# A change to a kernel

A Trainium2 kernel in raw Bass. Each change is traced through the code before it is run; then its result is given, and at the end why.

## The inputs

From the reference program:

~~~python
D_MODEL = 1024
BATCH = 1
SEQ = 128
DEPTH = 2
DEC_BATCH = 1
DEC_SEQ = 512
PAST_LEN = 128
GRID_W = 64
GLA_HEADS = 4
GLA_DK = 128
GLA_DV = 256
GLA_LOWRANK = 16
GLA_TAU = 16.0
GLA_CHUNK = 64
FNET_GROUPS = 4
FNET_DG = 128
PEER_HEADS = 8
PEER_NKEYS = 128
PEER_DQ = 256
PEER_TOPK = 16
PEER_EXPERTS = PEER_NKEYS * PEER_NKEYS
PEER_BLOCK = 128
ROPE_THETA = 10000.0
EPS = 1e-6
QK_W = GLA_HEADS * GLA_DK
V_W = GLA_HEADS * GLA_DV
F_W = FNET_GROUPS * FNET_DG
IN_W = 2 * QK_W + 2 * V_W + 2 * GLA_LOWRANK + F_W + 2 * D_MODEL
kernel_name = "hybrid_gla_fnet_peer_diffusion_step"
_drawn_inputs = setup_inputs
def setup_inputs(seed: int = 0) -> dict:
    key = jax.random.key(seed)
    ks = jax.random.split(key, 24)
    f32 = jnp.float32
    nrm = lambda k, shape, s: jax.random.normal(k, shape, f32) * s
    D = D_MODEL
    return {
        "x_prompt": nrm(ks[0], (BATCH, SEQ, D), 1.0),
        "x_sample": nrm(ks[1], (DEC_BATCH, DEC_SEQ, D), 1.0),
        "state_gla": nrm(ks[2], (DEC_BATCH, DEPTH, 2, GLA_HEADS, GLA_DK, GLA_DV), 2.0),
        "c": nrm(ks[3], (DEC_BATCH, D), 1.0),
        "c_ctx": nrm(ks[4], (D,), 1.0),
        "w_mod": nrm(ks[5], (DEPTH, D, 6 * D), 0.5 * D ** -0.5),
        "b_mod": nrm(ks[6], (DEPTH, 6 * D), 0.02),
        "norm1": 1.0 + nrm(ks[7], (DEPTH, D), 0.02),
        "w_in": nrm(ks[8], (DEPTH, D, IN_W), D ** -0.5),
        "w_af": nrm(ks[9], (DEPTH, GLA_LOWRANK, QK_W), GLA_LOWRANK ** -0.5),
        "b_af": nrm(ks[10], (DEPTH, QK_W), 0.1),
        "w_ab": nrm(ks[11], (DEPTH, GLA_LOWRANK, QK_W), GLA_LOWRANK ** -0.5),
        "b_ab": nrm(ks[12], (DEPTH, QK_W), 0.1),
        "gla_norm": 1.0 + nrm(ks[13], (DEPTH, V_W), 0.02),
        "w_gla_out": nrm(ks[14], (DEPTH, V_W, D), V_W ** -0.5),
        "w_four_out": nrm(ks[15], (DEPTH, F_W, D), F_W ** -0.5),
        "w_out": nrm(ks[16], (DEPTH, D, D), D ** -0.5),
        "norm2": 1.0 + nrm(ks[17], (DEPTH, D), 0.02),
        "w_query": nrm(ks[18], (DEPTH, D, PEER_HEADS * PEER_DQ), D ** -0.5),
        "sub_keys": nrm(ks[19], (DEPTH, PEER_HEADS, 2, PEER_NKEYS, PEER_DQ // 2), (PEER_DQ // 2) ** -0.5),
        "expert_u": nrm(ks[20], (DEPTH, PEER_EXPERTS, D), D ** -0.5),
        "expert_v": nrm(ks[21], (DEPTH, PEER_EXPERTS, D), 1.0),
        "final_norm": 1.0 + nrm(ks[22], (D,), 0.02),
    }
def setup_inputs(seed=0):
    import zlib
    import numpy as np
    out = dict(_drawn_inputs(seed))
    spreads = {}
    factors = {'state_gla': 2.973, 'gla_norm': 3.782, 'final_norm': 2.822}
    for name, (base, spread) in spreads.items():
        noise = np.random.default_rng([zlib.crc32(name.encode()), seed]).standard_normal(out[name].shape)
        drawn = base * np.exp(spread * noise) if base else spread * noise
        out[name] = __import__('jax').numpy.asarray(drawn.astype(out[name].dtype))
    for name, factor in factors.items():
        out[name] = (out[name] * factor).astype(out[name].dtype)
    return out
~~~

## The kernel

This version passes the check below. Parts that the changes do not touch are left out, as marked.

~~~python
# ... lines 1 to 3 stand in the diff
from concourse import mybir
F32 = mybir.dt.float32
U32 = mybir.dt.uint32
ALU = mybir.AluOpType
ACT = mybir.ActivationFunctionType
AX_X = mybir.AxisListType.X
EXP_LN = "natural_log_exp_and_others"
P = 128
D = 1024
KC = D // P
DEPTH = 2
TP, TS = 128, 512
T = TP + TS
CTX, LAT = 0, 1
N = (TP, TS)
NT = (TP // P, TS // P)
COLS = (slice(0, TP), slice(TP, T))
GRID_W = 64
HEADS, DV = 4, 256
CHUNK = 64
NCH = (TP // CHUNK, TS // CHUNK)
STEPS = (NCH[0], NCH[1] - 1)
LOWRANK = 16
TAU = 16.0
GROUPS = 4
# ... lines 29 to 34 left out
SLOTS = 4
# ... lines 36 to 38 left out
PICKS = PH * TOPK
# ... lines 40 to 60 left out
C_ID, C_IOTA, C_ROT, C_COS, C_SIN = 0, 128, 256, 384, 896
C_MF, C_MB, C_RESET, C_CDSD = 1408, 1536, 1664, 2176
C_W = 2432
WCOLS = 256
SLOT = KC * WCOLS * 4
MODS = 6 * D // WCOLS
MOD_FIRST = 4
# ... lines 68 to 86 left out
MOD_EARLY, MOD_UNDER_CTX, MOD_BEFORE_QUERIES = MODS // 3 - MOD_FIRST, 28, 36
# ... lines 88 to 107 left out
    row, col = tok // GRID_W, tok % GRID_W
# ... lines 109 to 114 left out
    same = (s // CHUNK) == (t // CHUNK)
# ... lines 116 to 129 left out
def weave(*programs):
    waiting = []
    for n, program in enumerate(programs):
        at = next(program, None)
        if at is not None:
            waiting.append((at, n, program))
    while waiting:
        first = min(waiting, key=lambda w: w[:2])
        waiting.remove(first)
        at = next(first[2], None)
        if at is not None:
# ... lines 141 to 151 stand in the diff
def lat_place(p):
    return LAT_AT + LAT_PLACE * p
def query_us(h, j):
# ... lines 155 to 164 left out
def exp_place(u):
    first, pace = unit_piece(u)
# ... lines 167 to 171 left out
    free, before, plan = [(n, None) for n in range(PAIRS)], PAIRS, []
    for p in range(NT[LAT] * PICKS):
        for at, more in JOINED[l]:
# ... lines 175 to 194 left out
LATE_CTX_US = 1195.0
# ... lines 196 to 204 left out
        l, rows, columns = w.shape
# ... lines 206 to 233 left out
def build(nc, x_prompt, x_sample, vectors, w_mod_first, w_mod_turned, cond_rows, w_qk, w_v, w_r, w_lr, w_u, w_zg, w_zf, w_gla_out, w_four_out, w_out,
# ... lines 235 to 239 left out
    def place(name, shape, dt=F32, at=None):
        n = int(np.prod(shape[1:])) * 4
        off = cursor[0] if at is None else at[0]
        t = nc.alloc_sbuf_tensor_at(name, shape, dt, offset=off)
        nxt = (off + n + 31) & ~31
        if at is None:
            cursor[0] = nxt
        else:
            at[0] = nxt
        return t
# ... lines 250 to 254 left out
    one = place("one", [P, 1])
    columns = place("columns", [P, 24 + 80 * DEPTH])
    cols0, cols = columns[:, 0:24], [columns[:, 24 + 80 * l:104 + 80 * l] for l in range(DEPTH)]
# ... lines 258 to 260 left out
    wab = place("wab", [2 * LOWRANK, 2, 2, P])
# ... lines 262 to 268 left out
    zone = slots_at + SLOTS * SLOT
    end = nc.sbuf_usable_end
    slot, raw8, raw4 = [], [], []
    for i in range(SLOTS):
        at = slots_at + i * SLOT
        slot.append(place(f"slot{i}", [P, KC, WCOLS], at=[at]))
        raw8.append(place(f"wraw{i}", [P, KC, P], at=[at]))
        raw4.append(place(f"fraw{i}", [P, GROUPS, P], at=[at]))
    def mix_area(s):
        n, nt, tag = N[s], NT[s], ("ctx", "lat")[s]
# ... lines 279 to 285 stand in the diff
        a.kdT = place(f"kdT_{tag}", [P, 2, n], at=[g[0]])
        a.tmp = place(f"tmp_{tag}", [P, 2, n], at=g)
        a.e2 = place(f"e2_{tag}", [P, 2, n], at=g)
# ... lines 289 to 291 left out
        a.on = place(f"on_{tag}", [P, nt, DV], at=g)
# ... lines 293 to 296 left out
        a.wlr = place(f"wlr_{tag}", [P, KC, 2 * LOWRANK], at=g)
        a.lrT = place(f"lrT_{tag}", [2 * LOWRANK, n], at=g)
# ... lines 299 to 304 stand in the diff
        a.oT = place(f"oT_{tag}", [P, KC, n], at=[zone + o_at])
        a.fourT = place(f"fourT_{tag}", [P, GROUPS, n], at=[zone])
        a.ab = place(f"ab_{tag}", [P, nt, GROUPS, 2, P], at=[zone + 16 * n])
        a.table = place(f"table_{tag}", [P, TABLE_W[s]], at=[zone + 48 * n])
        a.mT = place(f"mT_{tag}", [P, KC, n], at=[zone + 16 * n])
        a.end = zone + area_end
# ... lines 311 to 327 left out
        a.step = place(f"step_{tag}", [P, 2, HH, TOPK], at=at)
# ... lines 329 to 381 left out
    ident = cst[:, C_ID:C_ID + 128]
    rotT = cst[:, C_ROT:C_ROT + 128]
    iota = cst[:, C_IOTA:C_IOTA + 128]
    cos, sin = cst[:, C_COS:C_COS + TS], cst[:, C_SIN:C_SIN + TS]
    mask = [cst[:, C_MF:C_MF + 128].bitcast(U32), cst[:, C_MB:C_MB + 128].bitcast(U32)]
    reset = cst[:, C_RESET:C_RESET + TS]
    cdsd = cst[:, C_CDSD:C_CDSD + 256]
    with ExitStack() as ctx:
        pair = [ctx.enter_context(nc.psum_tensor(f"pair{i}", [P, D], F32)) for i in range(4)]
        ps = [pair[i // 2][:, (i % 2) * 512:(i % 2 + 1) * 512] for i in range(8)]
        def mix_banks(s):
# ... lines 393 to 398 left out
            else:
                b.A, b.B, b.V, b.O = pair[1][:, :], pair[2][:, :], pair[3][:, :], pair[2][:, :]
                b.all = ps[2:8]
# ... lines 402 to 408 stand in the diff
            return ctx.enter_context(nc.semaphore(name))
        s_const, s_tab, s_x, s_cols = sem("const_loaded"), sem("tables_loaded"), sem("x_loaded"), sem("columns_loaded")
        s_slot = [sem(f"slot{i}_loaded") for i in range(SLOTS)]
        s_wlr, s_wab, s_init, s_table = sem("wlr_loaded"), sem("wab_loaded"), sem("states_loaded"), sem("fourier_loaded")
# ... lines 413 to 427 left out
        s_lr, s_lrT = sem("lr_mm"), sem("lr_ready")
        s_qk, s_q, s_k, s_rot = sem("qk_mm"), sem("q_copied"), sem("k_copied"), sem("rot_mm")
        s_gate, s_gx, s_gl, s_ex, s_dec = (sem("gate_mm"), sem("gate_x"), sem("gate_log"), sem("exponents"),
                                           sem("decays_exp"))
        s_vm, s_vc, s_rm, s_re, s_r = sem("v_mm"), sem("v_copied"), sem("r_mm"), sem("r_exp"), sem("r_silu")
        s_scal, s_kdm, s_kd = sem("qk_scaled"), sem("kd_turned"), sem("kd_copied")
        s_am, s_a, s_ds, s_st = sem("att_mm"), sem("att_masked"), sem("dstate_mm"), sem("state_step")
        s_om, s_on, s_ont, s_o = sem("o_mm"), sem("o_normed"), sem("o_turned"), sem("o_gated")
        s_um, s_uc, s_f1, s_f1c, s_f2, s_f2c = (sem("u_mm"), sem("u_copied"), sem("fourier_d"), sem("fourier_d_copied"),
# ... lines 437 to 443 left out
        s_xn, s_xnc = sem("x_natural"), sem("x_natural_copied")
# ... lines 445 to 453 left out
        def hold(eng, semaphore, value):
            if value > 0:
                eng.wait_ge(semaphore, value)
                eng.sem_inc(s_passed, 1)
        def need(eng, semaphore, value):
            if value > 0:
                eng.wait_ge(semaphore, value)
        nc.all_engine_barrier()
        block = ctx.enter_context(nc.Block())
        def head_no(l, s, h):
            return (2 * l + s) * HEADS + h
        def step_no(l, s, h):
            return l * HEADS * (STEPS[0] + STEPS[1]) + s * HEADS * STEPS[0] + h * STEPS[s]
        OM = (1, 2)
        def om_no(l, s, h):
            return l * HEADS * (OM[0] + OM[1]) + s * HEADS * OM[0] + h * OM[s]
        def f1_no(l, s):
            return l * 2 * (NT[0] + NT[1]) + s * 2 * NT[0]
# ... lines 472 to 481 left out
        def loaded(what):
            f = FILL[what]
            return s_slot[f % SLOTS], FILL_VALUE[f]
        def slot_of(what):
            return FILL[what] % SLOTS
# ... lines 487 to 503 left out
        def _(sp):
# ... lines 505 to 507 left out
            for f, what in enumerate(FILLS):
# ... lines 509 to 520 left out
                if kind == "qk":
# ... lines 522 to 525 left out
                    if h == 0:
                        sp.dma_start(area[s].wlr[:, :, :], w_lr[l, 0]).then_inc(s_wlr, 16)
# ... lines 528 to 530 left out
                    sp.dma_start(wab[0:LOWRANK, it % 2, 0, :], w_af[l][:, h * P:(h + 1) * P]).then_inc(s_wab, 16)
                    sp.dma_start(wab[LOWRANK:2 * LOWRANK, it % 2, 1, :], w_ab[l][:, h * P:(h + 1) * P]).then_inc(s_wab, 16)
                    sp.dma_start(full[:, :, :], w_qk[l, h]).then_inc(s_slot[w], 16)
                elif kind == "v":
                    sp.dma_start(full[:, :, :], w_v[l, h]).then_inc(s_slot[w], 16)
                elif kind == "r":
                    sp.dma_start(full[:, :, :], w_r[l, h]).then_inc(s_slot[w], 16)
                elif kind == "u":
                    sp.dma_start(raw8[w][:, :, :], w_u[l, h]).then_inc(s_slot[w], 16)
                elif kind == "z":
                    z, i = what[3], what[4]
# ... lines 542 to 548 stand in the diff
                elif kind == "out":
                    sp.dma_start(raw8[w][:, :, :], w_out[l, h]).then_inc(s_slot[w], 16)
                else:
                    sp.dma_start(full[:, :, :], w_query[l, h]).then_inc(s_slot[w], 16)
            hold(sp, s_h[CTX], (2 * DEPTH + 1) * KC)
            sp.dma_start(y_prompt, hT[:, :, COLS[CTX]]).then_inc(s_y, 16)
            for k in range(0, KC, 2):
                hold(sp, s_h[LAT], 2 * DEPTH * KC + k + 2)
                sp.dma_start(y_sample[:, k:k + 2, :], hT[:, k:k + 2, COLS[LAT]]).then_inc(s_y, 16)
# ... lines 558 to 626 left out
        def _(pe):
            def mm(out, lhsT, rhs, first, last):
                return pe.matmul(out, lhsT, rhs, start=first, stop=last)
# ... lines 630 to 640 left out
            def modulation(j):
                if j > 0:
                    turn_row(j - 1)
                pe.wait_ge(*loaded(("mod", j)))
                w = slot[slot_of(("mod", j))]
                for k in range(KC):
                    last = mm(ps[1][0:2, 0:WCOLS], scond[:, k, :], w[:, k, :], k == 0, k == KC - 1)
                last.then_inc(s_mod, 1)
            def mix(l, s, at):
                n, nt, b, a, i0 = N[s], NT[s], bank[s], area[s], 2 * l + s
                hs = [hT[:, k, COLS[s]] for k in range(KC)]
                half = lambda ap, j: ap[:, j * n:(j + 1) * n]
                yield at(-35.0)
                if s == CTX and l > 0:
                    pe.wait_ge(s_xnc, l * (NT[0] + NT[1]))
# ... lines 656 to 660 left out
                pe.wait_ge(s_wlr, 16 * (i0 + 1))
                for k in range(KC):
# ... lines 663 to 675 stand in the diff
                        pe.wait_ge(s_k, it + 1)
                        mm(half(b.A, 0), rotT, a.qk[:, 0, :], True, True)
                        mm(half(b.A, 1), rotT, a.qk[:, 1, :], True, True).then_inc(s_rot, 1)
                yield at(0.0)
# ... lines 680 to 718 stand in the diff
                            last = pe.transpose(half(b.A, d)[:, t * P:(t + 1) * P], a.dx[:, d, t * P:(t + 1) * P], ident)
                    last.then_inc(s_kdm, 1)
                    yield at(x0 + 41.0)
                    pe.wait_ge(s_r, it + 1)
                    for d in range(2):
                        for t in range(nt):
                            tile = slice(t * P, (t + 1) * P)
# ... lines 726 to 746 stand in the diff
                        out = b.O[:, t * DV:(t + 1) * DV]
                        for d in range(2):
                            pe.matmul(out, a.att[:, d, t * P:(t + 1) * P], a.v[:, t, :], start=(d == 0), stop=False,
                                      skip_group_check=True)
                        for part in range(2):
                            ch = 2 * t + part
                            for d in range(2):
                                last = pe.matmul(out[part * CHUNK:(part + 1) * CHUNK, :],
                                                 a.bx[:, d, ch * CHUNK:(ch + 1) * CHUNK], a.hist[:, d, prev_state(s, ch, d), :],
                                                 start=False, stop=(d == 1), skip_group_check=True)
# ... lines 757 to 787 stand in the diff
                    for t in range(nt):
                        for q in range(2):
# ... lines 790 to 792 left out
                for z in range(KC):
                    for i in range(4):
                        yield at(MERGE_US + MERGE_Z_US * z + 5.6 * i)
                        product = 4 * z + i
                        if z == 0 and i == 0:
                            pe.wait_ge(s_f2c, i0 + 1)
                        pe.wait_ge(*loaded(("z", l, s, z, i)))
# ... lines 800 to 824 left out
            def loaded_qk(l, s, h):
                return loaded(("qk", l, s, h))
# ... lines 827 to 923 left out
            def latent_sums(l):
                s, p0, places = LAT, place_of(l, LAT), NT[LAT] * PICKS
                for p in range(places):
# ... lines 927 to 939 left out
                    if p % PICKS in (3, 19) and t >= 1:
                        half = p % PICKS // 16
# ... lines 942 to 946 left out
                for half in range(2):
# ... lines 948 to 950 left out
                    pe.wait_ge(s_xu[s], 2 * tile_no(l, s, t) + half)
                    turn_out(l, s, t, half, out_nat[t])
            def last_norm(s, at):
                yield at(0.0)
                pe.wait_ge(s_xnc, DEPTH * (NT[0] + NT[1]))
                sum_squares(s, 2 * DEPTH, ps[4][:, 0:N[s]])
            pe.wait_ge(s_const, 16)
            pe.wait_ge(s_set, 1)
            pe.wait_ge(s_cond, 1)
# ... lines 960 to 968 stand in the diff
        @block.scalar
        def _(act):
            table = ["none"]
            def af(out, in_, fn, **kw):
                if fn in (ACT.Exp, ACT.Ln) and table[0] != EXP_LN:
                    nc.scalar.preload_act_table_set(EXP_LN)
                    table[0] = EXP_LN
                if fn == ACT.Gelu_apprx_tanh:
                    table[0] = "gelu"
                return nc.scalar.activation(out, in_, fn, **kw)
# ... lines 979 to 991 left out
            def mix(l, s, at):
                n, nt, b, a, i0 = N[s], NT[s], bank[s], area[s], 2 * l + s
# ... lines 994 to 1009 left out
                act.wait_ge(s_lr, i0 + 1)
                af(a.lrT[:, :], b.lr, ACT.Copy).then_inc(s_lrT, 1)
                def copy_query(it):
                    act.wait_ge(s_qk, it + 1)
                    af(a.qk[:, 0, :], b.A[:, 0:n], ACT.Copy, scale=float(P) ** -0.5).then_inc(s_q, 1)
                    if s == CTX:
                        af(a.qk[:, 1, :], b.A[:, n:2 * n], ACT.Copy).then_inc(s_k, 1)
                yield at(13.5)
                copy_query(head_no(l, s, 0))
                for h in range(HEADS):
                    it, x0 = head_no(l, s, h), head_us(h)
                    yield at(x0 + 3.0)
                    act.wait_ge(s_gx, it + 1)
                    af(a.tmp[:, :, :], a.gx[:, :, :], ACT.Abs)
                    act.drain()
# ... lines 1025 to 1041 stand in the diff
                    act.drain()
# ... lines 1043 to 1062 stand in the diff
                    af(a.ors[:, 0:nt], a.oss[:, 0:nt], ACT.Ln, bias=eps[:, :], scale=1.0 / DV)
                    act.drain()
                    af(a.ors[:, 0:nt], a.ors[:, 0:nt], ACT.Exp, scale=-0.5)
                    act.drain()
                    for t in range(nt):
                        last = af(a.on[:, t, :], b.O[:, t * DV:(t + 1) * DV], ACT.Copy, scale=a.ors[:, t:t + 1])
                    last.then_inc(s_on, 1)
# ... lines 1070 to 1089 stand in the diff
                    act.wait_ge(s_part[1], zn + 1)
                    need(act, s_mg, zn)
                    for i in range(2):
# ... lines 1093 to 1121 left out
            def context_queries(l, at):
                s, p0, n0 = CTX, context_area(l), (2 * l + CTX) * PH
                bank0 = CONTEXT_BANK[l]
                def score_copy(h):
                    act.wait_ge(s_sm, 2 * (n0 + h + 1))
                    af(p0.sc[:, 0, h, :, :], ps[bank0 + h % 2][:, 0:2 * P].rearrange("p (j n) -> p j n", j=2), ACT.Copy).then_inc(s_sc, 2)
                for h in range(PH):
                    yield at(20.0 + CTX_HEAD * h + 5.0)
                    act.wait_ge(s_qm, 2 * (n0 + h + 1))
                    need(act, s_sm, 2 * (n0 + h - 1) if h >= 2 else 0)
                    af(p0.qry[h % 2][:, :, :], ps[bank0 + h % 2][:, 0:2 * P].rearrange("p (j n) -> p j n", j=2), ACT.Copy).then_inc(s_qc, 2)
                    if h >= 1:
                        yield at(20.0 + CTX_HEAD * h + 7.5)
                        score_copy(h - 1)
                yield at(28.5 + CTX_HEAD * PH)
                score_copy(PH - 1)
                yield at(32.0 + CTX_HEAD * PH)
                natural(l, s, 0, pair[CONTEXT_TURN[l]], in_place(s, 0))
                for u in range(2):
                    yield at(CTX_CHOOSE + CTX_CHOOSE_PACE * (21 * u + 15) + 2.0)
                    exps(l, s, u)
# ... lines 1143 to 1174 left out
            def latent_sums(l):
                s, p0, places = LAT, place_of(l, LAT), NT[LAT] * PICKS
                def sums_copied(t):
                    act.wait_ge(s_pv[s], (tile_no(l, s, t) + 1) * PICKS)
                    af(out_nat[t][:, :], pair[1][:, :], ACT.Copy).then_inc(s_on2, 1)
                for p in range(places):
                    t, w, c = p // PICKS, p % PICKS, p % ARAWS
                    yield lat_place(p) + 1.4
                    if p in UNIT_AT[s]:
                        act.wait_ge(s_idx, unit_no(l, s) + UNIT_AT[s][p] + 1)
                    act.wait_ge(s_dot[s], p0 + p + 1)
                    af(gel_lat[:, c:c + 1], araw_lat[:, c:c + 1], ACT.Gelu_apprx_tanh)
                    act.drain()
                    af(coef_lat[:, c:c + 1], gel_lat[:, c:c + 1], ACT.Copy, scale=peer[s].wts[:, t, w:w + 1])
                    if w == 0 and t >= 1:
                        sums_copied(t - 1)
                    act.drain()
                    if p >= DIAGS:
                        act.wait_ge(s_pv[s], p0 + p - DIAGS + 1)
                    af(diag[p % DIAGS][:, :], ident, ACT.Copy, scale=coef_lat[:, c:c + 1]).then_inc(s_diag, 1)
                    if p in EXP_AFTER:
                        exps(l, s, EXP_AFTER[p])
                yield lat_added(places - 1) + 3.0
                sums_copied(NT[s] - 1)
# ... lines 1199 to 1217 left out
            act.wait_ge(s_crow, 16)
            row_gates(crow, csig)
            for j in range(MOD_FIRST):
# ... lines 1221 to 1230 stand in the diff
            act.wait_ge(s_new, DEPTH * HEADS * 2 * 16)
        @block.vector
        def _(dve):
            v = nc.vector
            tt, ts, stt = v.tensor_tensor, v.tensor_scalar, v.scalar_tensor_tensor
# ... lines 1236 to 1282 left out
            def modulation(these, at):
                for n, m in enumerate(these):
                    for i in range(2):
                        yield at(2.0 * n + i)
                        mod_rows(m, i)
            def mix(l, s, at):
                n, nt, nch, b, a, i0 = N[s], NT[s], NCH[s], bank[s], area[s], 2 * l + s
# ... lines 1290 to 1300 left out
                dve.wait_ge(s_tab, 16)
                def copy_key(it):
# ... lines 1303 to 1308 stand in the diff
                    it, x0 = head_no(l, s, h), head_us(h)
                    yield at(x0 + 2.2)
# ... lines 1311 to 1326 stand in the diff
                    dve.drain()
                    v.tensor_tensor_scan(a.bx[:, 0, :], reset[:, 0:n], a.gx[:, 0, :], 0.0, ALU.mult, ALU.add)
# ... lines 1329 to 1336 left out
                    tt(chunks(a.dx[:, 0, :]), spread(0), chunks(a.bx[:, 0, :]), ALU.subtract)
                    tt(chunks(a.tmp[:, 1, :]), spread(1), chunks(a.tmp[:, 0, :]), ALU.subtract)
# ... lines 1339 to 1345 stand in the diff
                    if s == CTX:
                        dve.wait_ge(s_k, it + 1)
# ... lines 1348 to 1357 stand in the diff
                                                 mask[d].unsqueeze(1).to_broadcast([P, nt, P]),
# ... lines 1359 to 1365 stand in the diff
                            need(dve, s_new, 32 * (l * HEADS + h))
                        dve.wait_ge(s_ds, step_no(l, s, h) + i + 1)
# ... lines 1368 to 1385 stand in the diff
                    x0, zn = MERGE_US + MERGE_Z_US * z, z_no(l, s, z)
                    yield at(x0 + 22.5)
# ... lines 1388 to 1392 left out
                    tt(a.mT[:, z, :], a.sg[0][:, :], a.sg[1][:, :], ALU.add).then_inc(s_mg, 1)
                for chunk in range(KC):
                    yield at(OUT_US + OUT_C_US * chunk + 6.0)
                    dve.wait_ge(s_out, z_no(l, s, chunk) + 1)
                    stt(xT[:, chunk, c], b.all[(4 * KC + chunk) % nb][:, 0:n], modT[l][:, 16 + chunk, s:s + 1], xT[:, chunk, c],
                        ALU.mult, ALU.add).then_inc(s_x1[s], 1)
                yield at(NORM2_US + 9.0)
                norm(s, 2 * l + 1, lambda k: nscale[l][:, 1, k, s:s + 1], lambda k: modT[l][:, 24 + k, s:s + 1])
            def choose(l, s, u, at):
                a = context_area(l) if s == CTX else peer[s]
                t, h0, nh = UNITS[s][u]
                hs = slice(0, nh)
# ... lines 1405 to 1510 left out
            def context_choices(l, at):
                for u in range(2):
                    first = CTX_CHOOSE + 21 * u * CTX_CHOOSE_PACE
                    yield from choose(l, CTX, u, lambda x, first=first: at(first + CTX_CHOOSE_PACE * x))
# ... lines 1515 to 1573 left out
            v.memset(wab[:, :, :, :], 0.0).then_inc(s_zero, 1)
# ... lines 1575 to 1581 left out
            tt(scond[:, :, 1], scond[:, :, 1], cols0[:, 0:8], ALU.mult).then_inc(s_cond, 1)
            conditions(1, crow, csig)
            for m in range(MOD_EARLY):
                for i in range(2):
                    if (m, i) == (MOD_EARLY - 1, 1):
                        dve.wait_ge(s_mt, MOD_FIRST)
                        n = 4 * MOD_FIRST
# ... lines 1589 to 1600 stand in the diff
_OUTS = [(P, KC, TP), (P, KC, TS), (1, DEPTH, 2, HEADS, P, DV)]
def kernel(**inputs):
# ... lines 1603 to 1615 left out
~~~

## The check

Each version is built for the chip and then run in the instruction-level simulator with its race detector on. The run must end, and the outputs must be finite and agree with the reference within bounds. A version can fail by a data race, a semaphore race, a deadlock, NaN or inf, wrong values, a read of memory that it has not written, or a refusal by the build. The simulator fills memory that was never written with NaN and refuses most reads of bytes that still belong to an earlier tile.

## Change 1, to the kernel above

~~~diff
--- before.py
+++ after.py
@@ -1,3 +1,4 @@
+import itertools
 from contextlib import ExitStack
 import concourse.bass as bass
 import numpy as np
@@ -141,11 +142,13 @@
             waiting.append((max(at, first[0]), first[1], first[2]))
 def clock(start, pace):
     return lambda x: start + pace * x
-HEAD_US = 92.0
-FOURIER_US, MERGE_US, MERGE_Z_US, OUT_US, OUT_C_US, NORM2_US = 384.0, 412.0, 20.0, 574.0, 6.0, 624.0
+HEAD_US = 68.0
+FOURIER_US, MERGE_US, MERGE_Z_US, OUT_US, OUT_C_US, NORM2_US = 288.0, 316.0, 20.0, 478.0, 6.0, 528.0
+def bent_clock(start, head_pace, pace):
+    return lambda x: start + head_pace * min(max(x, 0.0), FOURIER_US) + pace * (min(x, 0.0) + max(x - FOURIER_US, 0.0))
 def head_us(h):
     return 16.0 + HEAD_US * h
-CTX_AT, CTX_BEND, CTX_PLACE, CTX_PLACE_LATE, CTX_CHOOSE, CTX_CHOOSE_PACE = (195.0, 30.0), 480.0, (4.4, 6.0), (2.3, 2.3), 60.0, 3.0
+CTX_AT, CTX_BEND, CTX_PLACE, CTX_PLACE_LATE, CTX_CHOOSE, CTX_CHOOSE_PACE = (160.0, 30.0), 385.0, (4.8, 5.6), (2.3, 2.3), 60.0, 2.2
 CTX_HEAD = 8.0
 LAT_PLACE, LAT_AT, LAT_CHOOSE, LAT_CHOOSE_PACE = 2.6, 80.0, 52.0, 1.2
 LATE_HEADS, LATE_US, LATE_PACE = 4, 84.0, 18.0
@@ -279,7 +282,6 @@
         a = Area()
         g = [zone]
         a.qk = place(f"qk_{tag}", [P, 2, n], at=g)
-        a.rsil = place(f"rsil_{tag}", [P, 2, n], at=[g[0]])
         a.gx = place(f"gx_{tag}", [P, 2, n], at=g)
         a.bx = place(f"bx_{tag}", [P, 2, n], at=g)
         a.dx = place(f"dx_{tag}", [P, 2, n], at=g)
@@ -299,6 +301,7 @@
         u_at, sg_at, o_at, area_end = ((17408, 19456, 20480, 25600), (57344, 65536, 69632, 86016))[s]
         assert g[0] - zone <= u_at, (g[0] - zone, u_at)
         a.uT = place(f"uT_{tag}", [P, GROUPS, n], at=[zone + u_at])
+        a.rsil = place(f"rsil_{tag}", [P, 2, n], at=[zone + sg_at])
         a.rs = place(f"rs_{tag}", [P, n], at=[zone + sg_at])
         g = [zone + sg_at]
         a.sg = [place(f"sg{i}_{tag}", [P, n], at=g) for i in range(2)]
@@ -402,7 +405,9 @@
             b.U = ps[7][:, 0:n]
             b.lr = ps[7][0:2 * LOWRANK, 0:n]
             b.ss = ps[6][:, 0:n]
-            b.step = [(ps[6], ps[7]), (ps[4], ps[5])] if s == CTX else [(ps[2], ps[6]), (ps[3], ps[7])]
+            b.G = ps[4][:, 2 * n:4 * n] if s == CTX else pair[0][:, :]
+            b.step = [[ps[i][:, d * DV:(d + 1) * DV] for d in range(2)] for i in (6, 7)]
+            b.fourier = [ps[i] for i in ((6, 7, 4, 5) if s == CTX else (2, 3, 6, 7))]
             return b
         bank = [mix_banks(CTX), mix_banks(LAT)]
         def sem(name):
@@ -542,7 +547,7 @@
                     dst = raw4[w] if i == 3 else raw8[w]
                     sp.dma_start(dst[:, :, :], (w_zg, w_zf, w_gla_out, w_four_out)[i][l, z]).then_inc(s_slot[w], 16)
                     if z == 0 and i == 3:
-                        hold(sp, s_o, head_no(l, s, HEADS))
+                        hold(sp, s_om, om_no(l, s, HEADS - 1) + OM[s])
                         if s == CTX:
                             hold(sp, s_new, (l + 1) * HEADS * 32)
                         sp.dma_start(area[s].table[:, :], fourier[:, TABLE_AT[s]:TABLE_AT[s] + TABLE_W[s]]).then_inc(s_table, 16)
@@ -663,13 +668,35 @@
                     pe.wait_ge(s_h[s], (2 * l) * KC + k + 1)
                     last = mm(b.lr, a.wlr[:, k, :], hs[k], k == 0, k == KC - 1)
                 last.then_inc(s_lr, 1)
-                def query_key(h):
-                    pe.wait_ge(*loaded_qk(l, s, h))
+                def query_key(h, first=0, end=2 * KC):
+                    if first == 0:
+                        pe.wait_ge(*loaded_qk(l, s, h))
                     w = slot[slot_of(("qk", l, s, h))]
+                    for j, k in list(itertools.product(range(2), range(KC)))[first:end]:
+                        last = mm(half(b.A, j), w[:, k, j * P:(j + 1) * P], hs[k], k == 0, k == KC - 1)
+                    if end == 2 * KC:
+                        last.then_inc(s_qk, 1)
+                def gate(h):
+                    it = head_no(l, s, h)
+                    pe.wait_ge(s_wab, 32 * (it + 1))
+                    if s == CTX:
+                        pe.wait_ge(s_k, it + 1)
+                    for d in range(2):
+                        last = mm(half(b.G, d), wab[:, it % 2, d, :], a.lrT[:, :], True, True)
+                    last.then_inc(s_gate, 1)
+                def value(h):
+                    pe.wait_ge(*loaded(("v", l, s, h)))
+                    w = slot[slot_of(("v", l, s, h))]
+                    for t in range(nt):
+                        for k in range(KC):
+                            last = mm(b.V[:, t * DV:(t + 1) * DV], hs[k][:, t * P:(t + 1) * P], w[:, k, :], k == 0, k == KC - 1)
+                    last.then_inc(s_vm, 1)
+                def turn_normed(h):
+                    pe.wait_ge(s_on, head_no(l, s, h) + 1)
                     for j in range(2):
-                        for k in range(KC):
-                            last = mm(half(b.A, j), w[:, k, j * P:(j + 1) * P], hs[k], k == 0, k == KC - 1)
-                    last.then_inc(s_qk, 1)
+                        for t in range(nt):
+                            last = pe.transpose(half(b.B, j)[:, t * P:(t + 1) * P], a.on[:, t, j * P:(j + 1) * P], ident)
+                    last.then_inc(s_ont, 1)
                 def rope_partners(it):
                     if s == LAT:
                         pe.wait_ge(s_q, it + 1)
@@ -680,39 +707,31 @@
                 query_key(0)
                 yield at(14.0)
                 rope_partners(head_no(l, s, 0))
+                yield at(head_us(0))
+                pe.wait_ge(s_lrT, i0 + 1)
+                if (l, s) == (0, LAT):
+                    pe.wait_ge(s_xnc, 1)
+                gate(0)
+                yield at(head_us(0) + 2.0)
+                value(0)
                 for h in range(HEADS):
                     it, x0 = head_no(l, s, h), head_us(h)
-                    yield at(x0)
-                    if h == 0:
-                        pe.wait_ge(s_lrT, i0 + 1)
-                    pe.wait_ge(s_wab, 32 * (it + 1))
-                    need(pe, s_o, it)
-                    for d in range(2):
-                        last = mm(half(b.B, d), wab[:, it % 2, d, :], a.lrT[:, :], True, True)
-                    last.then_inc(s_gate, 1)
-                    yield at(x0 + 2.0)
-                    pe.wait_ge(*loaded(("v", l, s, h)))
-                    w = slot[slot_of(("v", l, s, h))]
-                    for t in range(nt):
-                        for k in range(KC):
-                            last = mm(b.V[:, t * DV:(t + 1) * DV], hs[k][:, t * P:(t + 1) * P], w[:, k, :], k == 0, k == KC - 1)
-                    last.then_inc(s_vm, 1)
-                    yield at(x0 + 16.0)
+                    yield at(x0 + 18.5)
                     pe.wait_ge(*loaded(("r", l, s, h)))
                     w = slot[slot_of(("r", l, s, h))]
-                    pe.wait_ge(s_gx, it + 1)
+                    need(pe, s_o, it)
                     for j in range(2):
                         for k in range(KC):
                             last = mm(half(b.B, j), w[:, k, j * P:(j + 1) * P], hs[k], k == 0, k == KC - 1)
                     last.then_inc(s_rm, 1)
-                    yield at(x0 + 30.0)
+                    yield at(x0 + 32.0)
                     pe.wait_ge(*loaded(("u", l, s, h)))
                     w = raw8[slot_of(("u", l, s, h))]
                     pe.wait_ge(s_vc, it + 1)
                     for k in range(KC):
                         last = mm(b.U, w[:, k, :], hs[k], k == 0, k == KC - 1)
                     last.then_inc(s_um, 1)
-                    yield at(x0 + 38.0)
+                    yield at(x0 + 39.0)
                     pe.wait_ge(s_scal, it + 1)
                     for d in range(2):
                         for t in range(nt):
@@ -726,21 +745,21 @@
                             last = mm(half(b.B, d)[:, tile], a.e2[:, d, tile], a.bx[:, d, tile], True, True)
                     last.then_inc(s_am, 1)
                     for i in range(STEPS[s]):
-                        yield at(x0 + 44.0 + 2.6 * i)
+                        yield at(x0 + 43.0 + 14.0 * i / STEPS[s])
                         if i == 0:
                             pe.wait_ge(s_kd, it + 1)
                             pe.wait_ge(s_uc, it + 1)
                         if i >= 2:
                             pe.wait_ge(s_st, step_no(l, s, h) + i - 1)
-                        if i == 1:
-                            pe.wait_ge(s_a, it + 1)
                         for d in range(2):
                             ch = step_chunk(s, i, d)
                             q = slice((ch % 2) * CHUNK, (ch % 2 + 1) * CHUNK)
-                            last = mm(b.step[i % 2][d][:, 0:DV], a.kdT[q, d, (ch // 2) * P:(ch // 2 + 1) * P],
+                            last = mm(b.step[i % 2][d], a.kdT[q, d, (ch // 2) * P:(ch // 2 + 1) * P],
                                       a.v[q, ch // 2, :], True, True)
                         last.then_inc(s_ds, 1)
-                    yield at(x0 + 63.0)
+                        if h < HEADS - 1:
+                            query_key(h + 1, 2 * KC * i // STEPS[s], 2 * KC * (i + 1) // STEPS[s])
+                    yield at(x0 + 60.0)
                     pe.wait_ge(s_a, it + 1)
                     pe.wait_ge(s_st, step_no(l, s, h) + STEPS[s])
                     for t in range(nt):
@@ -757,31 +776,33 @@
                         if t % 2 == 1 or t == nt - 1:
                             last.then_inc(s_om, 1)
                     if h < HEADS - 1:
-                        yield at(x0 + 73.0)
-                        query_key(h + 1)
-                    yield at(x0 + 87.5)
-                    pe.wait_ge(s_on, it + 1)
-                    for j in range(2):
-                        for t in range(nt):
-                            last = pe.transpose(half(b.B, j)[:, t * P:(t + 1) * P], a.on[:, t, j * P:(j + 1) * P], ident)
-                    last.then_inc(s_ont, 1)
-                    if h < HEADS - 1:
-                        yield at(x0 + 89.5)
+                        x0 = head_us(h + 1)
+                        yield at(x0)
+                        gate(h + 1)
+                        yield at(x0 + 2.0)
+                        value(h + 1)
+                        yield at(x0 + 15.5)
+                        turn_normed(h)
+                        yield at(x0 + 16.5)
                         rope_partners(it + 1)
                 yield at(FOURIER_US)
+                pe.wait_ge(s_tab, 16)
+                nb, f0 = len(b.fourier), f1_no(l, s)
+                for i in range(2 * nt):
+                    if i == nb:
+                        yield at(FOURIER_US + 4.0)
+                        turn_normed(HEADS - 1)
+                    if i >= nb:
+                        pe.wait_ge(s_f1c, f0 + i - nb + 1)
+                    t = i // 2
+                    for g in (2 * (i % 2), 2 * (i % 2) + 1):
+                        last = mm(b.fourier[i % nb][:, (g % 2) * 256:(g % 2 + 1) * 256], a.uT[:, g, t * P:(t + 1) * P], cdsd, True, True)
+                    last.then_inc(s_f1, 1)
+                if 2 * nt <= nb:
+                    turn_normed(HEADS - 1)
+                nb = len(b.all)
+                yield at(FOURIER_US + 9.0)
                 pe.wait_ge(s_o, head_no(l, s, HEADS))
-                pe.wait_ge(s_uc, head_no(l, s, HEADS))
-                pe.wait_ge(s_tab, 16)
-                nb, f0 = len(b.all), f1_no(l, s)
-                for t in range(nt):
-                    for g in range(GROUPS):
-                        i = 2 * t + g // 2
-                        if g % 2 == 0 and i >= nb:
-                            pe.wait_ge(s_f1c, f0 + i - nb + 1)
-                        last = mm(b.all[i % nb][:, (g % 2) * 256:(g % 2 + 1) * 256], a.uT[:, g, t * P:(t + 1) * P], cdsd, True, True)
-                        if g % 2 == 1:
-                            last.then_inc(s_f1, 1)
-                yield at(FOURIER_US + 9.0)
                 pe.wait_ge(s_f1c, f0 + 2 * nt)
                 pe.wait_ge(s_table, 16 * (i0 + 1))
                 for g in range(GROUPS):
@@ -960,9 +981,9 @@
             for j in range(MOD_FIRST):
                 modulation(j)
             turn_row(MOD_FIRST - 1)
-            weave(mix(0, CTX, clock(0.0, 0.38)))
+            weave(mix(0, CTX, bent_clock(0.0, 0.514, 0.38)))
             weave(mix(0, LAT, clock(85.0, 1.0)), context_queries(0, clock(0.0, 1.0)), context_sums(0))
-            weave(latent_queries(0), latent_sums(0), mix(1, CTX, clock(310.0, 1.32)), context_queries(1, clock(LATE_CTX_US, 1.0)))
+            weave(latent_queries(0), latent_sums(0), mix(1, CTX, bent_clock(310.0, 1.786, 1.32)), context_queries(1, clock(LATE_CTX_US, 1.0)))
             weave(mix(1, LAT, clock(85.0, 1.0)), context_sums(1))
             weave(latent_queries(1), latent_sums(1), last_norm(CTX, clock(330.0, 1.5)))
             weave(last_norm(LAT, clock(0.0, 1.0)))
@@ -1025,17 +1046,17 @@
                     af(a.tmp[:, :, :], a.tmp[:, :, :], ACT.Exp, scale=-1.0)
                     act.drain()
                     af(a.tmp[:, :, :], a.tmp[:, :, :], ACT.Ln, bias=one[:, :]).then_inc(s_gl, 1)
-                    yield at(x0 + 16.0)
-                    act.wait_ge(s_vm, it + 1)
-                    af(a.v[:, :, :].rearrange("p t e -> p (t e)"), b.V, ACT.Copy).then_inc(s_vc, 1)
-                    yield at(x0 + 17.5)
+                    yield at(x0 + 14.5)
                     act.wait_ge(s_ex, it + 1)
                     af(a.e2[:, :, :], a.bx[:, :, :], ACT.Exp, scale=-1.0 / TAU)
                     act.drain()
                     af(a.bx[:, :, :], a.bx[:, :, :], ACT.Exp, scale=1.0 / TAU)
                     af(a.dx[:, :, :], a.dx[:, :, :], ACT.Exp, scale=1.0 / TAU)
                     af(a.dec[:, :, :], a.tot[:, :, :], ACT.Exp, scale=1.0 / TAU).then_inc(s_dec, 1)
-                    yield at(x0 + 30.0)
+                    yield at(x0 + 16.0)
+                    act.wait_ge(s_vm, it + 1)
+                    af(a.v[:, :, :].rearrange("p t e -> p (t e)"), b.V, ACT.Copy).then_inc(s_vc, 1)
+                    yield at(x0 + 32.5)
                     act.wait_ge(s_rm, it + 1)
                     rr = a.on[:, :, :].rearrange("p t e -> p (t e)")
                     af(rr, b.B, ACT.Exp, scale=-1.0)
@@ -1043,20 +1064,23 @@
                     af(rr, rr, ACT.Ln, bias=one[:, :])
                     act.drain()
                     af(rr, rr, ACT.Exp, scale=-1.0).then_inc(s_re, 1)
-                    yield at(x0 + 37.5)
+                    yield at(x0 + 39.2)
                     act.wait_ge(s_um, it + 1)
                     af(a.uT[:, h, :], b.U, ACT.Copy).then_inc(s_uc, 1)
-                    yield at(x0 + 40.5)
+                    yield at(x0 + 41.0)
                     act.wait_ge(s_kdm, it + 1)
                     af(a.kdT[:, :, :], pairs(b.A), ACT.Copy).then_inc(s_kd, 1)
+                    if h < HEADS - 1:
+                        yield at(x0 + 58.0)
+                        copy_query(it + 1)
                     if s == CTX:
-                        yield at(x0 + 55.0)
+                        yield at(x0 + 59.0)
                         hold(act, s_st, step_no(l, s, h) + STEPS[s])
                         for d in range(2):
                             act.dma_start(new_state[0, l, d, h], a.hist[:, d, STEPS[s], :]).then_inc(s_new, 16)
                     for t in range(nt):
                         if t % 2 == 0:
-                            yield at(x0 + 68.0 + 2.5 * t)
+                            yield at(x0 + 63.0 + 1.8 * t)
                             act.wait_ge(s_om, om_no(l, s, h) + t // 2 + 1)
                         af(a.on[:, t, :], b.O[:, t * DV:(t + 1) * DV], ACT.Square, accum_out=a.oss[:, t:t + 1])
                     act.drain()
@@ -1070,20 +1094,18 @@
                     if s == LAT and h < HEADS - 1:
                         hold(act, s_om, om_no(l, s, h) + OM[s])
                         states(h + 1)
-                    if h < HEADS - 1:
-                        yield at(x0 + 87.0)
-                        copy_query(it + 1)
-                f0, nb = f1_no(l, s), len(b.all)
+                f0, nb = f1_no(l, s), len(b.fourier)
                 yield at(FOURIER_US + 1.0)
                 for i in range(2 * nt):
                     act.wait_ge(s_f1, f0 + i + 1)
-                    af(a.ab[:, i // 2, 2 * (i % 2):2 * (i % 2) + 2, :, :], b.all[i % nb], ACT.Copy).then_inc(s_f1c, 1)
+                    af(a.ab[:, i // 2, 2 * (i % 2):2 * (i % 2) + 2, :, :], b.fourier[i % nb], ACT.Copy).then_inc(s_f1c, 1)
                 yield at(FOURIER_US + 20.0)
                 act.wait_ge(s_f2, i0 + 1)
                 yield at(FOURIER_US + 26.0)
                 for g in range(GROUPS):
                     last = af(a.fourT[:, g, :], b.all[g][:, 0:n], ACT.Copy)
                 last.then_inc(s_f2c, 1)
+                nb = len(b.all)
                 for z in range(KC):
                     x0, zn = MERGE_US + MERGE_Z_US * z, z_no(l, s, z)
                     yield at(x0 + 11.5)
@@ -1221,10 +1243,10 @@
                 act.wait_ge(s_mod, j + 1)
                 need(act, s_mt, j)
                 af(mrow[:, :], ps[1][0:2, 0:WCOLS], ACT.Copy).then_inc(s_mr, 1)
-            weave(mix(0, CTX, clock(0.0, 0.38)))
+            weave(mix(0, CTX, bent_clock(0.0, 0.514, 0.38)))
             weave(mix(0, LAT, clock(85.0, 1.0)), context_queries(0, clock(0.0, 1.0)), context_sums(0),
                   late_conditions(clock(MOD_LATE_US, 1.0)))
-            weave(latent_queries(0), latent_sums(0), mix(1, CTX, clock(310.0, 1.32)), context_queries(1, clock(LATE_CTX_US, 1.0)))
+            weave(latent_queries(0), latent_sums(0), mix(1, CTX, bent_clock(310.0, 1.786, 1.32)), context_queries(1, clock(LATE_CTX_US, 1.0)))
             weave(mix(1, LAT, clock(85.0, 1.0)), context_sums(1))
             weave(latent_queries(1), latent_sums(1), last_norm(CTX, clock(330.0, 1.5)))
             weave(last_norm(LAT, clock(0.0, 1.0)))
@@ -1303,6 +1325,12 @@
                     if s == LAT:
                         dve.wait_ge(s_qk, it + 1)
                         v.tensor_copy(a.qk[:, 1, :], b.A[:, n:2 * n]).then_inc(s_k, 1)
+                def gated(h):
+                    dve.wait_ge(s_ont, head_no(l, s, h) + 1)
+                    for j in range(2):
+                        gn = cols[l][:, 64 + 2 * h + j:65 + 2 * h + j]
+                        last = stt(a.oT[:, 2 * h + j, :], b.B[:, j * n:(j + 1) * n], gn, a.rsil[:, j, :], ALU.mult, ALU.mult)
+                    last.then_inc(s_o, 1)
                 yield at(14.0)
                 copy_key(head_no(l, s, 0))
                 for h in range(HEADS):
@@ -1311,16 +1339,8 @@
                     dve.wait_ge(s_gate, it + 1)
                     for d in range(2):
                         bias = cols[l][:, 72 + 4 * d + h:73 + 4 * d + h]
-                        last = ts(a.gx[:, d, :], b.B[:, d * n:(d + 1) * n], bias, None, ALU.add)
+                        last = ts(a.gx[:, d, :], b.G[:, d * n:(d + 1) * n], bias, None, ALU.add)
                     last.then_inc(s_gx, 1)
-                    yield at(x0 + 2.6)
-                    if s == LAT:
-                        dve.wait_ge(s_rot, l * HEADS + h + 1)
-                        for q in range(2):
-                            tt(a.qk[:, q, :], a.qk[:, q, :], cos, ALU.mult)
-                            tt(a.e2[:, q, :], b.A[:, q * n:(q + 1) * n], sin, ALU.mult)
-                        dve.drain()
-                        tt(a.qk[:, :, :], a.qk[:, :, :], a.e2[:, :, :], ALU.add)
                     yield at(x0 + 7.0)
                     dve.wait_ge(s_gl, it + 1)
                     stt(a.gx[:, :, :], a.gx[:, :, :], 0.0, a.tmp[:, :, :], ALU.min, ALU.subtract)
@@ -1339,7 +1359,18 @@
                     tt(a.dx[:, 1, :], a.tmp[:, 0, :], a.gx[:, 1, :], ALU.subtract)
                     dve.drain()
                     tt(a.bx[:, 1, :], a.tmp[:, 1, :], a.gx[:, 1, :], ALU.add).then_inc(s_ex, 1)
-                    yield at(x0 + 21.5)
+                    if h > 0:
+                        yield at(x0 + 16.5)
+                        gated(h - 1)
+                    if s == LAT:
+                        yield at(x0 + 18.0)
+                        dve.wait_ge(s_rot, l * HEADS + h + 1)
+                        for q in range(2):
+                            tt(a.qk[:, q, :], a.qk[:, q, :], cos, ALU.mult)
+                            tt(a.gx[:, q, :], b.A[:, q * n:(q + 1) * n], sin, ALU.mult)
+                        dve.drain()
+                        tt(a.qk[:, :, :], a.qk[:, :, :], a.gx[:, :, :], ALU.add)
+                    yield at(x0 + 22.0)
                     dve.wait_ge(s_dec, it + 1)
                     qb = a.qk[:, 0, :].unsqueeze(1).to_broadcast([P, 2, n])
                     kb = a.qk[:, 1, :].unsqueeze(1).to_broadcast([P, 2, n])
@@ -1348,10 +1379,10 @@
                     tt(a.dx[:, :, :], a.dx[:, :, :], kb, ALU.mult)
                     tt(a.e2[:, :, :], a.e2[:, :, :], kb, ALU.mult)
                     tt(a.bx[:, :, :], a.bx[:, :, :], qb, ALU.mult).then_inc(s_scal, 1)
-                    yield at(x0 + 34.0)
+                    yield at(x0 + 36.0)
                     dve.wait_ge(s_re, it + 1)
                     tt(a.rsil[:, :, :], pairs(b.B), pairs(a.on[:, :, :].rearrange("p t e -> p (t e)")), ALU.mult).then_inc(s_r, 1)
-                    yield at(x0 + 43.5)
+                    yield at(x0 + 43.0)
                     hold(dve, s_am, it + 1)
                     for d in range(2):
                         last = v.copy_predicated(a.att[:, d, :].rearrange("p (t n) -> p t n", n=P),
@@ -1359,7 +1390,7 @@
                                                  b.B[:, d * n:(d + 1) * n].rearrange("p (t n) -> p t n", n=P))
                     last.then_inc(s_a, 1)
                     for i in range(STEPS[s]):
-                        yield at(x0 + 45.8 + 2.6 * i)
+                        yield at(x0 + 44.6 + 14.0 * i / STEPS[s])
                         if i == 0 and s == LAT:
                             dve.wait_ge(s_init, 32 * (l * HEADS + h + 1))
                         if i == 0 and s == CTX:
@@ -1368,18 +1399,14 @@
                         for d in range(2):
                             ch = step_chunk(s, i, d)
                             last = stt(a.hist[:, d, i + 1, :], a.hist[:, d, i, :], a.dec[:, d, ch:ch + 1],
-                                       b.step[i % 2][d][:, 0:DV], ALU.mult, ALU.add)
+                                       b.step[i % 2][d], ALU.mult, ALU.add)
                         last.then_inc(s_st, 1)
                         dve.drain()
                     if h < HEADS - 1:
-                        yield at(x0 + 87.2)
+                        yield at(x0 + 58.0)
                         copy_key(it + 1)
-                    yield at(x0 + 89.5)
-                    dve.wait_ge(s_ont, it + 1)
-                    for j in range(2):
-                        gn = cols[l][:, 64 + 2 * h + j:65 + 2 * h + j]
-                        last = stt(a.oT[:, 2 * h + j, :], b.B[:, j * n:(j + 1) * n], gn, a.rsil[:, j, :], ALU.mult, ALU.mult)
-                    last.then_inc(s_o, 1)
+                yield at(FOURIER_US + 6.0)
+                gated(HEADS - 1)
                 c = COLS[s]
                 nb = len(b.all)
                 for z in range(KC):
@@ -1589,12 +1616,12 @@
                         tt(modT[0][:, 0:n // 2, :], ps[1][:, WCOLS:WCOLS + n].rearrange("p (n q) -> p n q", q=2),
                            cols[0][:, 0:n // 2].unsqueeze(2).to_broadcast([P, n // 2, 2]), ALU.add)
                     mod_rows(m, i)
-            weave(mix(0, CTX, clock(0.0, 0.38)), modulation(range(MOD_EARLY, MOD_UNDER_CTX), clock(-5.0, 3.6)))
+            weave(mix(0, CTX, bent_clock(0.0, 0.514, 0.38)), modulation(range(MOD_EARLY, MOD_UNDER_CTX), clock(-5.0, 3.6)))
             weave(mix(0, LAT, clock(85.0, 1.0)), context_choices(0, clock(0.0, 1.0)), context_sums(0),
                   late_conditions(clock(MOD_LATE_US, 1.0)),
                   modulation(range(MOD_UNDER_CTX, MOD_BEFORE_QUERIES), clock(MOD_LATE_US + 6.0, 2.7)))
             weave(latent_sums(0), modulation(range(MOD_BEFORE_QUERIES, len(MOD_ROWS)), clock(0.0, 2.7)),
-                  mix(1, CTX, clock(310.0, 1.32)), context_choices(1, clock(LATE_CTX_US, 1.0)))
+                  mix(1, CTX, bent_clock(310.0, 1.786, 1.32)), context_choices(1, clock(LATE_CTX_US, 1.0)))
             weave(mix(1, LAT, clock(85.0, 1.0)), context_sums(1))
             weave(latent_sums(1), last_norm(CTX, clock(330.0, 1.5)))
             weave(last_norm(LAT, clock(0.0, 1.0)))
~~~

### Trace

1. Hunks in diff order.
- Import `itertools`.
- Clock constants, `bent_clock`, `CTX_AT` and the context paces. These order the weave only.
- `rsil` leaves the `qk` bytes for `zone + sg_at`.
- New `b.G` (CTX: ps4 columns 2n:4n; LAT: `pair[0]`), new `b.step` (halves of ps6 and ps7), new `b.fourier`.
- SP: the table load holds on `s_om` instead of `s_o`.
- PE: `query_key` is cut into pieces; `gate`, `value` and `turn_normed` become helpers; head h+1's gate and value precede head h's turn; Fourier starts before the last turn.
- ACT: exponents precede the V copy; `copy_query(it + 1)` moves to +58.
- DVE: `gated` is delayed into the next head; rope moves from +2.6 to +18.0 and uses `gx` as scratch instead of `e2`; `copy_key` moves to +58.
- Weave calls on PE, ACT and DVE use the new clocks.

2. `rsil` placement. LAT: 2·512·4 = 4096 bytes from 65536 end at 69632, which is `o_at`. CTX: 1024 bytes from 19456 end at 20480, again `o_at`. It aliases `rs` and `sg`. Does `sg` destroy it before the last `gated`? In the merge, ACT waits on `s_part`; PE reaches the merge only after `pe.wait_ge(s_o, head_no(l, s, HEADS))`. Closed by that wait. Over successive heads, `gated(h-1)` at +16.5 precedes the DVE write of `rsil` at +36.

3. `b.step`. LAT step 0 writes ps6, step 1 ps7, step 2 ps6 again. For i = 2 the wait is `s_st >= step_no + 1`, so step 0 has been read; i = 6 waits for step_no + 5, so step 4 has been read. The two directions take columns 0:256 and 256:512 of one bank, each a single matmul with start and stop, so clearing bits loses no partial sum. U in ps7 is covered by `s_uc` at i = 0, and V by `s_vc` before U. The removed `s_a` wait guarded the old CTX use of ps4 and ps5; no step writes those now.

4. The split query. LAT pieces run 16·i//7: 0–2, 2–4, 4–6, 6–9, 9–11, 11–13, 13–16. CTX pieces: 0–8, 8–16. All 16 products are issued, and `s_qk` rises at end 16. Target A was last read by the `kdT` copy, closed by `s_kd` at i = 0. Writing `qk[:, 0]` at ACT +58 follows `s_kdm`, which follows `s_scal`, so the old key and query are finished with. The DVE key copy follows the scaling on its own queue.

5. `gate`. CTX: G shares bank ps4 with A if A is there; `pe.wait_ge(s_k, it + 1)` lets ACT finish reading A first. LAT: `pair[0]` belonged to none of the LAT banks. For layer 0 an added `s_xnc >= 1` precedes the first gate. Whether `context_sums` puts anything into `pair[0]` stands in lines left out. Reuse of G by head h+1 follows a DVE read of head h that the `s_gx`, `s_gl`, `s_ex`, `s_dec`, `s_scal` chain puts before PE's transposes of head h.

6. O and B. LAT O and B are both `pair[2]`. `turn_normed(h)` waits on `s_on`, after ACT's reads of O. r of head h+1 waits `need(pe, s_o, it)`, so the turned values are consumed. `value(h+1)` uses `pair[3]`, whose last step was read by the `s_st` wait before O. The CTX bank of O is left out.

7. Table and Fourier. The table starts at zone+48n, 24576 for LAT. Buffers that PE reads there are finished once the last `s_om` has risen; where `on` falls depends on lines left out. LAT f1 banks are 2, 3, 6, 7, then again for i = 4..7 with waits on `s_f1c`; none is O's bank. The last turn goes before i = 4, with its `s_on` already on ACT's queue ahead of the f1 copies. No cycle: ACT's normalisation precedes the copies, and `gated(3)` needs only that turn.

8. Rope on DVE. The new order in LAT is: `tt(a.bx[:, 1, :], ...)` with `s_ex`; `gated(h-1)` if h > 0; wait `s_rot`; for q = 0, 1 the products into `qk` and `gx`; `dve.drain()`; `tt(a.qk[:, :, :], a.qk[:, :, :], a.gx[:, :, :], ALU.add)`. ACT read `gx` only for Abs, and `s_gl` came after it, so the new scratch is free of ACT.
Who orders the final add with its readers? Next come `yield at(x0 + 22.0)`, `dve.wait_ge(s_dec, it + 1)`, the Python views `qb` and `kb`, for CTX only a wait on `s_k`, and then `tt(a.dx[:, :, :], a.dx[:, :, :], kb, ALU.mult)`, where `kb` is `a.qk[:, 1, :]`. There is no drain between.

9. Does `s_dec` order them after all? ACT raises it after `act.wait_ge(s_ex, it + 1)`, and DVE raised `s_ex` before the rope began. The add carries no increment. So `s_dec` may already be satisfied while the add is in flight. The Trainium skill's VectorE page warns that the flush between DVE operations does not make a same-engine read-after-write safe, and measures a stale tail of a tile the previous op just wrote. The old place at +2.6 was followed, before the scaling, by the `s_gl` work and its `dve.drain()`; that drain now lies before the rope.

10. Can woven work supply a drain? The window is 18.0 to 22.0 of each LAT head. In layer 1 it is 85+16+68+18 = 187 to 191 for head 1 and 255 to 259 for head 2. The only partner there is `context_sums(1)`, whose DVE body is left out. If its places fall at 30 + 5.6p, p = 28 is at 186.8 and 29 at 192.4; p = 40 is at 254.0 and 41 at 259.6. Neither window then holds a place start. Extra yields inside a place could fall there, but nothing in the printed lines ties a drain to each window. In layer 0, choices and sums may cover some windows by accident.

11. Remaining DVE moves. `gated` reads B after `s_ont`, and its `rsil` was written a head earlier with the step drains between. `copy_key` at +58 is followed by the drain after the `gx` scan preparation before rope reads it. The writes of `gx` in the rope come after the reads by `bx` on the same in-order queue. These give no stronger fault.

12. Weighing. The buffers, banks and waits that were rearranged mostly close. The fault left is the LAT rope sum into `qk`, read by the next scaling product with neither drain nor semaphore, where every comparable write-then-read in the printed code has one. The race detector is the likely first to meet it. The forecast is a data race; what could save the version is unseen woven DVE work with a drain in every window.

Verdict before the run: it fails with a data race (chance of passing: 33 in 100).

### Result

The version failed with a data race.

~~~text
PsumBankConflict: PSUM bank conflict (core 0): PE WRITE(pair3) and the earlier PE WRITE(pair3) both use PSUM bank 6, partitions 0-31, and nothing orders them: the earlier instruction is PE instruction #111 and engine PE is only synchronized with PE instructions through #108. PSUM collision: two Tensor Engine matmuls from different row tiles (stationary operands at SBUF partitions 0 and 64, tiling mode 64x128) write the same PSUM bank quadrant (partitions 0-127 and 0-127) without ordering. The PE array runs different row tiles of one tiling mode concurrently; on trn2 this is NRT error 1004 (PSUM_COLLISION) at 4 or more fp32 columns per matmul and silently wrong sums at 1-2 columns.
Prior Instruction I-9208 :  PE Matmult wait:S[u_copied]>=1 out=[dt.float32@pair3_set:[[1024, 128], [1, 256]]] in=[dt.float32@v_ctx_97_set:[[256, 64], [1, 256]], dt.float32@kdT_ctx_92_set:[[256, 64], [1, 128]]] start_tensor_calc=True stop_tensor_calc=True tile_size=(64, 128) tile_position=(0, 0) 
Current Instruction I-9209 :  PE Matmult out=[dt.float32@pair3_set+256:[[1024, 128], [1, 256]]] in=[dt.float32@v_ctx_97_set+16384:[[256, 64], [1, 256]], dt.float32@kdT_ctx_92_set+16512:[[256, 64], [1, 128]]] start_tensor_calc=True stop_tensor_calc=True tile_size=(64, 128) tile_position=(64, 0)  update:S[dstate_mm]++1
~~~

## Trying a fix

PE #111 and the next matmul write `pair3` columns 0 and 256 onward, both in bank 6. Their stationary `kdT_ctx` slices start at partitions 0 and 64, because the two directions likely take chunks of opposite parity. These row tiles run concurrently; #108 is the last PE instruction synchronized. The new `b.step` line put both directions into one bank, `ps[6]` or `ps[7]`, in LAT too. Each direction needs its own bank. A is taken by the query pieces, so banks 6 and 7 must serve every step. Row halves then alternate within a bank and DVE reads it, so step i must wait for `s_st` of step i - 1. Separately, step 8's undrained rope sum in `qk` is a printed fault; it gets a drain.

~~~diff
--- before.py
+++ after.py
@@ -407,5 +407,5 @@
             b.ss = ps[6][:, 0:n]
             b.G = ps[4][:, 2 * n:4 * n] if s == CTX else pair[0][:, :]
-            b.step = [[ps[i][:, d * DV:(d + 1) * DV] for d in range(2)] for i in (6, 7)]
+            b.step = [[ps[6 + d][:, i * DV:(i + 1) * DV] for d in range(2)] for i in range(2)]
             b.fourier = [ps[i] for i in ((6, 7, 4, 5) if s == CTX else (2, 3, 6, 7))]
             return b
@@ -750,6 +750,6 @@
                             pe.wait_ge(s_kd, it + 1)
                             pe.wait_ge(s_uc, it + 1)
-                        if i >= 2:
-                            pe.wait_ge(s_st, step_no(l, s, h) + i - 1)
+                        if i >= 1:
+                            pe.wait_ge(s_st, step_no(l, s, h) + i)
                         for d in range(2):
                             ch = step_chunk(s, i, d)
@@ -1371,4 +1371,5 @@
                         dve.drain()
                         tt(a.qk[:, :, :], a.qk[:, :, :], a.gx[:, :, :], ALU.add)
+                        dve.drain()
                     yield at(x0 + 22.0)
                     dve.wait_ge(s_dec, it + 1)
~~~

Within a step the row tiles now hit different banks, and the `s_st` wait puts both the earlier matmuls and DVE's reads before the next step. DVE's step i needs only `s_ds` of that step, raised before PE waits, so no cycle forms. The drain orders the rope sum before its scaling. The remaining risk is what the first fault hid: LAT's `b.G` in `pair[0]` beside woven context work, CTX's left-out banks, and the table's earlier load. Chance of passing: 57 in 100.

The patched version failed with a data race.

~~~text
RaceCondition: Single-core race (core 0)
WRITE(gx_lat_116) without proper synchronization with prior op READ(gx_lat_116) which is DVE instruction #647, but this WRITE is only synchronized with DVE instructions through #646.
Prior Instruction I-27865 : DVE TensorTensor out=[dt.float32@bx_lat_117_set+512:[[1024, 128], [1, 512]]] in=[dt.float32@tmp_lat_120_set+512:[[1024, 128], [1, 512]], dt.float32@gx_lat_116_set+512:[[1024, 128], [1, 512]]] op=AluOpType.add  update:S[exponents]++1
Current Instruction I-27877 : DVE TensorTensor out=[dt.float32@gx_lat_116_set+512:[[1024, 128], [1, 512]]] in=[dt.float32@pair1_set+512:[[1024, 128], [1, 512]], dt.float32@cst_49_set+896:[[2432, 128], [1, 512]]] op=AluOpType.mult 
~~~

### A second try, on top of the first

The bank conflict does not show again; a second fault, which it hid, now does. DVE #647, I-27865, is `tt(a.bx[:, 1, :], ...)`, which reads `gx_lat_116` at 512 and raises `s_ex`. I-27877 is the rope product of q = 1, which writes that half of `gx` from `b.A` and `sin`, with DVE synchronized only through #646. The change set this off by taking `a.gx` for scratch in place of `a.e2` and moving the rope behind that read. `s_rot` comes from PE, whose chain does not wait for this `s_ex`, and step 11's in-order queue is not enough. The first try's drain comes after the products. A drain must stand before them; placed behind the `s_rot` wait, it covers head 0, and later heads with `gated` between.

~~~diff
--- before.py
+++ after.py
@@ -1366,4 +1366,5 @@
                         yield at(x0 + 18.0)
                         dve.wait_ge(s_rot, l * HEADS + h + 1)
+                        dve.drain()
                         for q in range(2):
                             tt(a.qk[:, q, :], a.qk[:, q, :], cos, ALU.mult)
~~~

The new drain finishes the read by #647 before either product writes `gx`; the two existing ones order the sum and the scaling after it. No count or wait changes, so no deadlock is added. The next `rsil` write follows `gated` through `s_o`, `s_rm` and `s_re`. The run may still meet a hidden fault in later LAT heads, in `pair[0]` beside `context_sums`, or where the table overlaps left-out buffers. Chance of passing: 66 in 100.

The patched version passed the check.

The run confirms both repairs together; the patched version was not run on a chip. The bank change and step wait cure the collision, and the drain before the rope orders the `gx` reuse. The drain after the rope was not tested alone. PE gives up running a step ahead of DVE. "must serve every step" is not shown for LAT: `pair[0]` holds `b.G`, read before the steps, and whether woven work also uses it stands in left-out lines. "needs only `s_ds`" misses step 0's `s_init` or `s_new`. "Each direction needs its own bank" is too strict: a wait between the two matmuls would also order them.

## Why change 1 failed

The rule stands on the Trainium skill's PSUM page: different row tiles may not access one bank together, and software must order them. Disjoint columns do not help. The old code gave the directions separate banks. A chip would be harmed: the message names error 1004 at 4 or more fp32 columns, and each matmul has 256. The checker also wants a DVE overwrite ordered after an earlier DVE read; the old rope used `e2` and ran before that read. The second message reports missing order only; the runs do not show that a chip would give wrong values there.

The trace in hindsight. It reached the outcome by a wrong cause: steps 8, 9 and 12 blamed the rope add read without a drain, which neither message names. The patched version adds `dve.drain()` there too, so that doubt was plausible but the runs do not settle it. Step 3 held the deciding lines and passed over the fault: its "so clearing bits loses no partial sum" is true but tests accumulation only. Step 11 named the second fault's write and read and passed them because they share an "in-order queue", which the second run refused. Step 12's "The fault left is the LAT rope sum" is false: two others were left. Step 1's "`rsil` leaves the `qk` bytes" is also false, without bearing on the result: `place` had already moved `g` past `qk`, so the old `rsil` lay on the bytes of `gx`. Steps 5, 6, 7 and 10 rested on left-out lines; step 10 guessed at woven places.

To carry over. When matmul outputs are packed into one PSUM bank, check the SBUF start partitions of their operands: products from different row tiles of one tiling mode that write the same bank quadrant need separate banks, or a wait or an explicit drain between them, even with disjoint columns. When a scratch buffer is swapped, check its last read too, on the same engine as well.
